# A change to a kernel

A Trainium2 kernel in raw Bass. Each change is traced through the code before it is run; then its result is given, and at the end why.

## The inputs

From the reference program:

~~~python
D_MODEL = 1024
BATCH = 1
SEQ = 512
DEPTH = 2
DEC_BATCH = 8
DEC_SEQ = 1
PAST_LEN = 1024
PAGE_SIZE = 128
DN_HEADS = 4
DN_DK = 128
DN_DV = 128
DN_CONV = 4
DN_CHUNK = 64
DA_HEADS = 4
DA_DH = 64
DA_DV = 2 * DA_DH
FFN_DIM = ((8 * D_MODEL // 3 + 127) // 128) * 128
PLE_DIM = 256
Q_BLOCK = 128
RMS_EPS = 1e-6
DN_QK = DN_HEADS * DN_DK
DN_V = DN_HEADS * DN_DV
DN_CONV_CH = 2 * DN_QK + DN_V
DA_QK = DA_HEADS * 2 * DA_DH
DA_V = DA_HEADS * DA_DV
IN_WIDTHS = (DN_CONV_CH, DN_V, DN_HEADS, DN_HEADS, DA_QK, DA_QK, DA_V, D_MODEL, D_MODEL)
D_IN = DN_CONV_CH + DN_V + 2 * DN_HEADS + 2 * DA_QK + DA_V + 2 * D_MODEL
kernel_name = "hybrid_deltanet_diffattn_macaron_step"
~~~

The reference program's inputs, by name, type and shape:

~~~text
x_prompt: float32 [1, 512, 1024]
x_sample: float32 [8, 1, 1024]
cache_k: float32 [2, 80, 128, 4, 128]
cache_v: float32 [2, 80, 128, 4, 128]
state_delta: float32 [2, 8, 4, 128, 128]
state_conv: float32 [2, 8, 3, 1536]
page_table: int32 [8, 8]
p_prompt: float32 [2, 1, 512, 256]
p_sample: float32 [2, 8, 1, 256]
norm_ffn1: float32 [2, 1024]
ffn1_w1: float32 [2, 1024, 2816]
ffn1_w3: float32 [2, 1024, 2816]
ffn1_w2: float32 [2, 2816, 1024]
norm_mix: float32 [2, 1024]
w_in: float32 [2, 1024, 5640]
dn_conv_w: float32 [2, 4, 1536]
dn_a_log: float32 [2, 4]
dn_dt_bias: float32 [2, 4]
dn_norm: float32 [2, 128]
da_lambda_q1: float32 [2, 64]
da_lambda_k1: float32 [2, 64]
da_lambda_q2: float32 [2, 64]
da_lambda_k2: float32 [2, 64]
da_norm: float32 [2, 128]
w_a: float32 [2, 512, 1024]
w_b: float32 [2, 512, 1024]
w_o: float32 [2, 1024, 1024]
norm_ffn2: float32 [2, 1024]
ffn2_w1: float32 [2, 1024, 2816]
ffn2_w3: float32 [2, 1024, 2816]
ffn2_w2: float32 [2, 2816, 1024]
norm_ple: float32 [2, 1024]
w_ple_gate: float32 [2, 1024, 1024]
w_ple: float32 [2, 256, 1024]
norm_final: float32 [1024]
~~~

## The kernel

This version passes the check below. Parts that the changes do not touch are left out, as marked.

~~~python
import math
from contextlib import ExitStack
import numpy as np
import concourse.bass as bass
from concourse import mybir
ALU = mybir.AluOpType
ACT = mybir.ActivationFunctionType
AXX = mybir.AxisListType.X
F32 = mybir.dt.float32
R32 = mybir.dt.float32r
I32 = mybir.dt.int32
P = 128
D = 1024
KD = D // P
# ... lines 15 to 18 left out
DEPTH = 2
# ... lines 20 to 40 left out
B_UP1, B_IN, B_GATE, B_O, B_UP2, B_PLE, NB = 0, 38, 52, 64, 68, 106, 112
# ... lines 42 to 107 left out
        self.sem, self.steps, self.iters, self.bias, self.count = sem, steps, iters, bias, 0
    def at(self, step, layer, i=0):
        n = len(self.steps)
        return layer * (self.iters * n) + i * n + (self.bias + self.steps.index(step) + 1)
# ... lines 112 to 118 left out
def hybrid_trunk(nc, A, O):
    ctx = ExitStack()
    with ctx:
        base = [(nc.sbuf_base + 31) // 32 * 32]
        def at(name, shape, dt, offset):
            return nc.alloc_sbuf_tensor_at(name, shape, dt, offset=offset)
# ... lines 125 to 170 left out
        ta = sb("ta", [P, 2, T])
# ... lines 172 to 180 left out
        accu = at("accu", [P, T], F32, tb_at + T * 4)
# ... lines 182 to 244 left out
        S, Sd, vn = hr.sb("S", [P, 2, H, P]), hr.sb("Sd", [P, H, P]), hr.sb("vn", [P, 2, 2 * P])
# ... lines 246 to 281 left out
        NH = 32
        NHS = 16
        FREE = 2
# ... lines 285 to 287 left out
        block_done = sem("block_done")
# ... lines 289 to 294 left out
        sq_ready = sem("sq_ready")
        acc_ready = sem("acc_ready")
# ... lines 297 to 368 left out
        n_pe = track("n_pe", " ".join(f"sum{k}" for k in range(8)))
# ... lines 370 to 405 left out
        def _(sp_):
            def load(L, n, p, src, cols=2048):
                sp_.wait_ge(split_done, L * NB + (n + 1))
# ... lines 409 to 418 left out
            def ffn(L, nb, up, down, hid):
                for n in range(0 if L or hid else 1, KF):
                    if n == 1:
                        sp_.wait_ge(block_done, L * NB + nb + FREE)
                    else:
                        sp_.wait_ge(split_done, L * NB + nb + (n or 1) + 1)
                    for q in range(2):
                        up_load(L, nb, up, n, q)
                for n in range(2 * KD):
                    sp_.wait_ge(split_done, L * NB + nb + KF + (n if n > 1 else 0) + 1)
# ... lines 429 to 433 left out
                    if hid and n == 1:
                        sp_.wait_ge(split_done, L * NB + nb + KF + FREE)
# ... lines 436 to 459 left out
            for L in range(DEPTH):
                ffn(L, 0, A["ffn1_up"], A["ffn1_down"], 0)
                seq(L, B_IN, B_IN + 2)
                sp_.wait_ge(evac, L * NE + (FREE + 30))
# ... lines 464 to 477 left out
                sp_.wait_ge(evac, L * NE + 42 + FREE)
                sp_.dma_start(O["kv"][L], U[:, U_K:U_K + 2 * H, :]).then_inc(kv_out, 16)
                sp_.wait_ge(block_done, L * NB + (B_GATE - 1 + FREE))
                for t in range(2):
                    cache_pages(sp_, A["cache_k"], L, t, known)
                sp_.wait_ge(split_done, L * NB + (B_GATE - 1 + FREE))
                state_load(L, 1)
                sp_.wait_ge(block_done, L * NB + (B_GATE + FREE))
# ... lines 486 to 516 left out
                for n in range(2):
                    load(L, B_PLE + n, n, A["w_ple"][L, n], cols=1024)
                for n in range(4):
                    load(L, B_PLE + 2 + n, n % 2, A["w_ple_gate"][L, n])
# ... lines 521 to 556 left out
        def _(pe):
            def product(slot, cols, ks, ms, rh, rl, bank, starts=True, stops=True, before=None, k0=0, at=0, done=block_done):
# ... lines 559 to 571 left out
            def split_ready(L, n):
                pe.wait_ge(split_done, L * NB + n + (FREE + 1))
            def banks_ready(L, u):
                pe.wait_ge(evac, L * NE + u + 1)
            def h_wait(L, nj):
                def wait(k):
                    pe.wait_ge(h_ready, L * NHS + (FREE + KD * (nj // 2) + k + 1))
# ... lines 579 to 587 left out
            def block_low(L, n, u, i, mid=None):
                split_ready(L, n)
                for m in range(2):
# ... lines 591 to 595 left out
                    elif i:
                        pe.wait_ge(evac, L * NE + u + FREE)
# ... lines 598 to 606 left out
                    last.then_inc(block_done if m else half_done, 1)
                    if m == 0 and mid:
                        mid()
            def norm_sum(L, nj):
                if L == 0 and nj == 0:
                    pe.wait_ge(loads, 16)
                pe.wait_ge(acc_ready, L * NH + KD * (nj + 1))
                if nj == 0:
                    for b, t in ((0, slice(0, 252)), (1, slice(252, 504)), (2, slice(504, T))):
                        last = nc.tensor.matmul(ps[:, b, HT:HT + t.stop - t.start], ones, accu[:, t], start=True, stop=True)
                    last.then_inc(sum_ready, 1)
                    return
                bank, a = (6, acc) if nj % 2 else (4, accu)
# ... lines 620 to 630 left out
            def up_waits(L, nb, ub, hid, n, f):
# ... lines 632 to 638 left out
                elif f == 4:
                    pe.wait_ge(split_done, n + (L * NB + nb + FREE + 1))
# ... lines 641 to 643 left out
            def up_product(p, f):
# ... lines 645 to 650 left out
                last.then_inc(block_done if f == 6 else up_form, 1)
# ... lines 652 to 657 left out
            def up_plain(L, nb, ub, hid, n, h, l, before=None):
# ... lines 659 to 661 left out
                for k in range(KD):
                    i, odd = divmod(k, 2)
                    if k == (0 if n else 1):
                        pe.wait_ge(split_done, n + (L * NB + nb + FREE + 1))
# ... lines 666 to 672 left out
                    for m, q in ((0, odd), (1, 3 - odd)):
# ... lines 674 to 679 left out
                        if k == KD - 1:
                            last.then_inc(block_done if m else up_form, 1 if m else 6)
            def ffn(L, nb, ub, nj, hid):
# ... lines 683 to 700 left out
                low = L * 2 * KF + hid * KF + FREE
# ... lines 702 to 704 left out
                for q in range(2):
                    for hf in range(2):
                        for j in range(4):
                            split_ready(L, nb + KF + 8 * q + 4 * hf + j)
                            if hf == 0:
                                pe.wait_ge(evac, L * NE + FREE + ub + (KF + j + 1 if q else KF - 1 + j // 2))
# ... lines 711 to 721 left out
            for L in range(DEPTH):
# ... lines 723 to 740 left out
                pe.wait_ge(evac, L * NE + (37 + FREE))
# ... lines 742 to 1088 left out
                def head_sum(k):
# ... lines 1090 to 1095 left out
                        last = nc.tensor.matmul(ps[:, 4 + 2 * (k % 2) + c, 0:HT], ones, tb[:, k % 2, c * HT:(c + 1) * HT],
                                                start=True, stop=True)
                    last.then_inc(n_pe.on(f"sum{k}", L), 1)
                def gate_mid(j):
                    head_sum(j)
                    if j == 0:
                        pe.wait_ge(q_dve.sem, q_dve.at("o", L))
                for j in range(8):
                    block_low(L, B_GATE + j, 44 + j, 8 + j, mid=lambda: gate_mid(j))
                pe.wait_ge(n_dve.sem, n_dve.at("yl3", L))
                pe.wait_ge(evac, L * NE + (52 + FREE))
                for t, (i, j) in enumerate(AB):
                    n = B_GATE + 8 + i
                    if j == 0:
                        split_ready(L, n)
                    elif i == 0:
                        pe.wait_ge(n_dve.sem, n_dve.at("yl7", L))
                    banks_ready(L, 52 + t)
                    product(n % 2, 256, 4, 2, Yh, Yl, 4 * (t % 2), k0=4 * j, at=1024 * j, done=block_done if j else a_done)
                for i in range(4):
                    block8(L, B_O + i, 60 + i, i % 2, None, rh=Mh, rl=Ml,
                           before=(lambda k: pe.wait_ge(g_dve.sem, g_dve.at(f"l{k // 2}", L))) if i == 0 else None)
                ffn(L, B_UP2, 64, 2, 1)
                pe.wait_ge(p_dve.sem, p_dve.at("lo", L))
                stand(pe, "pe")
                for i in range(4):
                    if i % 2 == 0:
                        split_ready(L, B_PLE + i // 2)
                    banks_ready(L, 94 + i)
                    product(i // 2, 512, 2, 2, PTh, PTl, 4 * (i % 2), at=256 * (i % 2), done=block_done if i % 2 else a_done)
                def ple_sum(k):
                    if k == 5:
                        banks_ready(L, 99)
                        norm_sum(L, 3)
                for i in range(4):
                    split_ready(L, B_PLE + 2 + i)
                    banks_ready(L, 98 + i)
                    if i == 1:
                        pe.wait_ge(rt_ready, L * NORMS + 4)
                    if i < 3:
                        product(i % 2, 256, KD, 2, Hh, Hl, 4 * (i % 2), before=None if i else ple_sum)
                    else:
                        product(1, 256, KD, 1, Hh, Hl, 4, done=ple_half)
                        if L + 1 < DEPTH:
                            product(1, 256, KD, 1, Hh, Hl, 6, at=P)
            for c in range(2):
                for k in range(KD):
                    o = k * 256 + P
                    h, l = whi[:, 1, o:o + P], wlo[:, 1, o:o + P]
                    for n, (w, x) in enumerate(((h, Hh), (h, Hl), (l, Hh))):
                        last = nc.tensor.matmul(ps[:, 6 + c, 0:HT], w, x[:, k, c * HT:(c + 1) * HT],
                                                start=k == 0 and n == 0, stop=k == KD - 1 and n == 2)
                last.then_inc(half_product, 1)
            for c in range(2):
                pe.wait_ge(half_evac2, c + 1)
                pe.wait_ge(acc_ready, DEPTH * NH - 1)
                nc.tensor.matmul(ps[:, 6 + c, 0:HT], ones, accu[:, c * HT:(c + 1) * HT], start=True, stop=False)
                pe.wait_ge(half_sq, c + 1)
                nc.tensor.matmul(ps[:, 6 + c, 0:HT], ones, ta[:, 1, c * HT:(c + 1) * HT], start=False, stop=True
                                 ).then_inc(half_sum, 1)
        def split_chunk_act(act, L, nj, m, par, ready):
            ready()
            act.wait_ge(h_ready, L * NHS + KD * (nj // 2) + m + 1)
            nc.scalar.activation(ta[:, par, :], Xc(m), ACT.Square).then_inc(sq_ready, 1)
            nc.scalar.activation(col(Hh, m), Xc(m), ACT.Copy, scale=gain(L, nj, m)).then_inc(hh_ready, 1)
        def split_chunk_dve(dve, L, nj, m, par):
            dve.drain()
            dve.wait_ge(sq_ready, L * NH + KD * nj + m + 1)
            nc.vector.tensor_tensor(acc[:, :], acc[:, :], ta[:, par, :], ALU.add).then_inc(acc_ready, 1)
            dve.wait_ge(hh_ready, L * NHS + KD * (nj // 2) + m + 1)
            nc.vector.scalar_tensor_tensor(out=col(Hl, m), in0=Xc(m), scalar=gain(L, nj, m), in1=col(Hh, m).bitcast(F32),
                                           op0=ALU.mult, op1=ALU.subtract).then_inc(h_ready, 1)
        def col(t, m):
            return t[:, bass.ds(m, 1), :].rearrange("p o t -> p (o t)")
        def Xc(m):
            return col(X, m)
        def at_s(x, s):
            return x[:, :, bass.ds(s, 1)].rearrange("p h o -> p (h o)")
        def gain(L, nj, m):
            return gains[:, bass.ds((L * NORMS + nj) * KD + m, 1)]
        def raw_act(act, L, nj, hid, m):
            i = m // 2
            if m % 2:
                nx = nc.scalar.activation(XR[:, 1:3, i, :], halves(X[:, m, :]), ACT.Copy, scale=gain(L, nj, m))
            else:
                nc.scalar.activation(XT[hid][:, 0, i, :], X[:, m, 0:HT], ACT.Copy, scale=gain(L, nj, m))
                nx = nc.scalar.activation(XR[:, 0, i, :], X[:, m, HT:T], ACT.Copy, scale=gain(L, nj, m))
            nx.then_inc(hx_hraw, 1)
        def raw_dve(dve, L, nj, hid, m):
            i = m // 2
            dve.wait_ge(hx_hraw, 8 * (2 * L + hid) + m + 1)
            def less(out, x, hi):
                return nc.vector.scalar_tensor_tensor(out=out, in0=x, scalar=gain(L, nj, m), in1=hi.bitcast(F32),
                                                      op0=ALU.mult, op1=ALU.subtract)
            if m % 2:
                nx = less(XR[:, 4:6, i, :], halves(X[:, m, :]), XR[:, 1:3, i, :])
            else:
                less(XT[hid][:, 1, i, :], X[:, m, 0:HT], XT[hid][:, 0, i, :])
                nx = less(XR[:, 3, i, :], X[:, m, HT:T], XR[:, 0, i, :])
            nx.then_inc(hx_raw, 1)
        def square_act(act, L, nj, m):
            if m > 1:
                act.wait_ge(acc_ready, L * NH + KD * nj + m - 1)
            nc.scalar.activation(ta[:, m % 2, :], X[:, m, :], ACT.Square).then_inc(sq_ready, 1)
        def square_dve(dve, L, nj, m):
            dve.wait_ge(sq_ready, L * NH + KD * nj + m + 1)
            nc.vector.tensor_tensor(accu[:, :], accu[:, :], ta[:, m % 2, :], ALU.add).then_inc(acc_ready, 1)
            dve.drain()
        def staged(L, hid, i):
            return SS[i][:, :, :] if L and not hid and i < 3 else HS0[:, 4:8, i, :]
# ... lines 1206 to 1231 left out
        def _(act):
            def A_(out, in_, func, **kw):
                return nc.scalar.activation(out, in_, func, **kw)
            def hi(L, n, p, i_half, cols=2048):
                act.wait_ge(block_done, L * NB + n + 1)
                act.wait_ge(raw_ready[p], L * (NB // 2 * 32) + i_half * 32 + 32)
# ... lines 1238 to 1245 left out
            def x_ready(L, u):
                return lambda: act.wait_ge(evac, L * NE + u + (FREE + 1))
            def plain_high(L, nb, hid, n, q):
                w, to = plain_parts(hid, n, q, 0)
                if L or hid or n or q:
                    act.wait_ge(raw_ready[n % 2], (L * NB + nb + n) // 2 * 32 + 32)
                else:
                    act.wait_ge(w_load, 16)
                if n > 1:
                    act.wait_ge(block_done, L * NB + nb + n + 1)
                A_(to, w, ACT.Copy).then_inc(hi_done if q else up_hi, 1 if q else 2)
            def up_high(L, nb, hid, n, g):
                if n == plain(L, hid):
                    act.wait_ge(block_done, L * NB + nb + (2 if n == 1 else n + 1))
                elif g == 2:
                    act.wait_ge(block_done, L * NB + nb + n - 1 + FREE + 1)
# ... lines 1262 to 1276 left out
            def up_silu(L, hid, n):
                act.wait_ge(ta_ready, up_first(L, hid) + n + 1)
                A_(ta[:, n % 2, :], ta[:, n % 2, :], ACT.Silu).then_inc(silu_done, 1)
# ... lines 1280 to 1282 left out
            def down_high(L, n, s, cols=11 * P):
                act.wait_ge(block_done, L * NB + n + 1)
                act.wait_ge(raw_ready[s % 2], (L * NB + n) // 2 * 32 + 32)
                A_(whi[:, s % 2, 0:cols], rawd[s % 2][:, :], ACT.Copy).then_inc(hi_done, 1)
            def ffn(L, nb, ub, nj, hid):
# ... lines 1288 to 1349 left out
                if hid:
                    for p in range(2):
                        hi(L, B_PLE + 2 + p, p, B_PLE // 2 + 1)
# ... lines 1353 to 1368 left out
            for L in range(DEPTH):
                ffn(L, 0, 0, 0, 0)
                with act.Fori(0, 3) as i:
                    for p in range(2):
                        hi(L, 40 + 2 * i + p, p, i + 20)
                        for q in range(2):
                            act.wait_ge(cv_ready, L * NCONV + (4 * i + 2 * p + q) + 1)
                            A_(U[:, bass.ds(4 * i + 2 * p + q, 1), 0:SEQ].rearrange("p o t -> p (o t)"), ta[:, q, 0:SEQ],
# ... lines 1377 to 1388 left out
                def l2_root(i, p):
# ... lines 1390 to 1392 left out
                    A_(halves(ta[:, p, :]), pair(4), ACT.Sqrt, bias=eps).then_inc(l_act.sem, 1)
# ... lines 1394 to 1527 left out
                def head_square(k):
                    if k > 1:
                        act.wait_ge(n_pe.sem, n_pe.at(f"sum{k - 2}", L))
# ... lines 1531 to 1536 left out
                def head_root(k):
                    act.wait_ge(n_pe.sem, n_pe.at(f"sum{k}", L))
                    if k > 1:
                        act.wait_ge(n_dve.sem, n_dve.at(f"y{k - 2}", L))
                    A_(halves(ta[:, k % 2, :]), pair(4 + 2 * (k % 2)), ACT.Sqrt, scale=1.0 / P, bias=eps).then_inc(n_act.on(f"rt{k}", L), 1)
# ... lines 1542 to 1545 left out
                for j in range(8):
# ... lines 1547 to 1550 left out
                    act.wait_ge(evac, L * NE + (44 + j) + (FREE + 1))
# ... lines 1552 to 1561 left out
                    x_ready(L, 60 + i)()
                    for m in (2 * i, 2 * i + 1):
                        raw_act(act, L, 2, 1, m)
                    for m in (2 * i, 2 * i + 1):
                        square_act(act, L, 2, m)
                    if i < 3:
                        form_scaled(act, L, 2, 1, i)
                        form_high(act, L, 1, i)
                    if i == 2:
                        for q in range(2):
                            plain_high(L, B_UP2, 1, 0, q)
                ffn(L, B_UP2, 64, 2, 1)
                for i in range(3):
                    if i < 2:
                        hi(L, B_PLE + 4 + i, i % 2, B_PLE // 2 + 2 + i // 2)
                    act.wait_ge(evac, L * NE + (98 + i) + (FREE + 1))
                    A_(pg[:, i % 2, :, :], pg[:, i % 2, :, :], ACT.Sigmoid).then_inc(e_act.sem, 1)
                    act.wait_ge(e_dve.sem, e_dve.at("x", L, i))
                    if L + 1 < DEPTH:
                        for m in (2 * i, 2 * i + 1):
                            raw_act(act, L + 1, 0, 0, m)
                    for q in range(2):
                        if i:
                            act.wait_ge(acc_ready, L * NH + KD * 4 + 2 * i + q - 1)
                        A_(ta[:, q, :], Xc(2 * i + q), ACT.Square).then_inc(sq_ready, 1)
                    if L + 1 < DEPTH:
                        form_scaled(act, L + 1, 0, 0, i)
                        if i == 1:
                            for q in range(2):
                                plain_high(L + 1, 0, 0, 0, q)
                act.wait_ge(pg_ready, L + 1)
                A_(pg[:, 1, 0, :], pg[:, 1, 0, :], ACT.Sigmoid).then_inc(sg_ready, 1)
                act.wait_ge(x_ready6, L + 1)
                if L + 1 < DEPTH:
                    raw_act(act, L + 1, 0, 0, 6)
                act.wait_ge(acc_ready, L * NH + KD * 4 + 5)
                A_(ta[:, 0, :], Xc(6), ACT.Square).then_inc(sq_ready, 1)
                if L + 1 < DEPTH:
                    act.wait_ge(evac, L * NE + 101 + (FREE + 1))
                    A_(pg[:, 1, 1, :], pg[:, 1, 1, :], ACT.Sigmoid).then_inc(e_act.sem, 1)
                    act.wait_ge(e_dve.sem, e_dve.at("x", L, 3))
                    raw_act(act, L + 1, 0, 0, 7)
                    for q in range(2):
                        plain_high(L + 1, 0, 0, 1, q)
                    act.wait_ge(acc_ready, L * NH + KD * 4 + 6)
                    A_(ta[:, 1, :], Xc(7), ACT.Square).then_inc(sq_ready, 1)
            def gate_half(c):
                act.wait_ge(half_evac2, c + 1)
                A_(pg[:, 1, 1, c * HT:(c + 1) * HT], pg[:, 1, 1, c * HT:(c + 1) * HT], ACT.Sigmoid).then_inc(half_gate, 1)
            def square_half(c):
                act.wait_ge(half_x, c + 1)
                A_(ta[:, 1, c * HT:(c + 1) * HT], X[:, KD - 1, c * HT:(c + 1) * HT], ACT.Square).then_inc(half_sq, 1)
            def root_half(c):
                act.wait_ge(half_sum, c + 1)
                A_(R[:, c * HT:(c + 1) * HT], ps[:, 6 + c, 0:HT], ACT.Sqrt, scale=1.0 / D, bias=eps).then_inc(half_root, 1)
            act.wait_ge(acc_ready, DEPTH * NH - 2)
            gate_half(0)
            square_half(0)
            gate_half(1)
            square_half(1)
            root_half(0)
            root_half(1)
        @block.gpsimd
        def _(pool):
            for s_, v in ((split_done, FREE), (block_done, FREE), (evac, FREE), (h_ready, FREE), (gl_done, FREE), (cv_done, 2)):
                pool.sem_inc(s_, v)
            def lo(L, n, p, cols=2048):
                pool.wait_ge(hi_done, L * NB + n + 1)
                nc.gpsimd.tensor_tensor(wlo[:, p, 0:cols], raw[:, p, 0:cols], whi[:, p, 0:cols].bitcast(F32), ALU.subtract
                                        ).then_inc(split_done, 1)
            def blocks(L, n0, pairs, cols=2048):
                with pool.Fori(0, pairs) as i:
                    for p in range(2):
                        lo(L, n0 + 2 * i + p, p, cols)
            def gate_low(L, hid, n):
                pool.wait_ge(gh_done, up_first(L, hid) + n + 1)
                nc.gpsimd.tensor_tensor(Gl[:, n, :], G0[:, n, :], Gh[:, n, :].bitcast(F32), ALU.subtract
                                        ).then_inc(gl_done, 1)
# ... lines 1640 to 1645 stand in the diff
                nc.gpsimd.memset(qz[:, :], 0.0)
                nc.gpsimd.memset(qa[:, :, :], 0.0).then_inc(q_pool.on("qz", L), 1)
                blocks(L, 46, 3)
                def mask(l, G):
                    if l:
                        if l > 1:
                            pool.wait_ge(d_pe.sem, d_pe.at(f"w{l - 2}{G}" if l > 2 else f"t0{G}", L))
                    else:
                        pool.wait_ge(d_dve.sem, d_dve.at(f"nt{G}", L))
                    last = nc.gpsimd.tensor_tensor(flat(NTl[:, G, l % 2, :]), flat(NT[:, G, :]), rows(M_ML + CH * l), ALU.mult)
                    if l == 0:
                        pool.drain()
                        last = nc.gpsimd.tensor_tensor(flat(NTl[:, G, 0, :]), flat(NTl[:, G, 0, :]), rows(M_I64), ALU.add)
                    last.then_inc(d_pool.on(f"m{l}{G}", L), 1)
                def decay(b):
                    pool.wait_ge(s_dve.sem, s_dve.at(f"x{b}", L))
                    x = st[b][:, :, :].rearrange("p s (h c) -> p (s h) c", h=H)
                    nc.gpsimd.tensor_tensor(x, x, col4(sab[:, 0, 4 * b:4 * b + 4, :].rearrange("p s h -> p (s h)"))
                                            .broadcast_to([P, 4 * H, P]), ALU.mult).then_inc(s_pool.on(f"a{b}", L), 1)
                mask(0, 0)
                mask(0, 1)
                mask(1, 0)
                mask(1, 1)
                decay(0)
                for l in range(2, LV):
                    if l == LV - 1:
                        decay(1)
                    for G in range(2):
                        mask(l, G)
                pool.wait_ge(d_pe.sem, d_pe.at("w51", L))
                nc.gpsimd.memset(Pz[:, :, :], 0.0).then_inc(q_pool.on("pz", L), 1)
                for h in range(H):
                    if h > 1:
                        pool.wait_ge(a_dve.sem, a_dve.at(f"max{h - 2}3", L))
                    elif h:
                        pool.wait_ge(q_pe.sem, q_pe.at("p", L))
                    else:
# ... lines 1683 to 1689 stand in the diff
            def TT(out, a_, b_, op):
                return V.tensor_tensor(out, a_, b_, op)
            def done(L, n):
                dve.wait_ge(block_done, L * NB + n + (FREE + 1))
            def lo(L, n, p, cols=2048):
                dve.wait_ge(hi_done, L * NB + n + 1)
                TT(wlo[:, p, 0:cols], raw[:, p, 0:cols], whi[:, p, 0:cols].bitcast(F32), ALU.subtract).then_inc(split_done, 1)
            def norm_rec(L, nj):
                dve.wait_ge(rt_ready, L * NORMS + (nj + 1))
                V.reciprocal(R[:, :], R[:, :])
                dve.drain()
            def up_low(L, nb, hid, n, g):
                w = WF[n % 2]
                if g == 2:
                    dve.wait_ge(hi_done, L * NB + nb + n + 1)
                    TT(ULb[:, :, :], w[1][:, :, :], UHb[:, :, :].bitcast(F32), ALU.subtract).then_inc(split_done, 1)
                else:
                    dve.wait_ge(up_hi, 2 * (up_first(L, hid) + n) + g + 1)
                    TT(ULa[:, 2 * g:2 * g + 2, :], w[0][:, 2 * g:2 * g + 2, :], UHa[:, 2 * g:2 * g + 2, :].bitcast(F32), ALU.subtract
                       ).then_inc(up_lo, 1)
            def plain_low(L, nb, hid, n, q):
                (w, h), (w, l) = plain_parts(hid, n, q, 0), plain_parts(hid, n, q, 1)
                if q:
                    dve.wait_ge(hi_done, L * NB + nb + n + 1)
                else:
                    dve.wait_ge(up_hi, 2 * (up_first(L, hid) + n) + 2)
                TT(l, w, h.bitcast(F32), ALU.subtract
                   ).then_inc(split_done if q else up_lo, 1 if q else 2)
            def up_sums(L, nb, hid, n):
                w, v = WF[n % 2]
                dve.wait_ge(raw_ready[n % 2], (L * NB + nb + n) // 2 * 32 + 32)
                TT(w[:, 1, :], w[:, 0, :], v[:, 2, :], ALU.add).then_inc(up_sum, 1)
                dve.drain()
                TT(w[:, 3, :], w[:, 1, :], v[:, 0, :], ALU.add).then_inc(up_sum, 1)
                TT(v[:, 2, :], v[:, 2, :], v[:, 0, :], ALU.add)
                dve.drain()
                TT(v[:, 1, :], w[:, 3, :], w[:, 2, :], ALU.add).then_inc(up_sum, 1)
            def up_u(L, nb, hid, n):
                done(L, nb + n)
                TT(halves(ta[:, n % 2, :]), pair(4 * (n % 2)), halves(R[:, :]), ALU.mult).then_inc(ta_ready, 1)
            def up_v(L, hid, n):
                v = halves(tb[:, n % 2, :])
                if n < plain(L, hid):
                    V.tensor_scalar(v, pair(4 * (n % 2) + 2), -1.0, None, ALU.mult).then_inc(evac, 1)
                else:
                    dve.wait_ge(up_copy, 4 * formed(L, hid, n) + 4)
                    TT(v, pair(4 * (n % 2) + 2), v, ALU.add).then_inc(evac, 1)
            def up_g(L, hid, n):
                dve.drain()
                dve.wait_ge(silu_done, up_first(L, hid) + n + 1)
                TT(G0[:, n, :], tb[:, n % 2, :], ta[:, n % 2, :], ALU.mult).then_inc(g_ready, 1)
            def down_low(L, n, s):
                dve.wait_ge(hi_done, L * NB + n + 1)
                TT(wlo[:, s % 2, 0:11 * P], rawd[s % 2][:, :], whi[:, s % 2, 0:11 * P].bitcast(F32), ALU.subtract).then_inc(split_done, 1)
            def ffn(L, nb, ub, nj, hid):
# ... lines 1745 to 1785 left out
                for s in range(2 * KD):
# ... lines 1787 to 1790 left out
                    if s % 8 > 3:
# ... lines 1792 to 1794 left out
                        V.scalar_tensor_tensor(out=X[:, m, :], in0=dt[:, :], scalar=-0.5, in1=X[:, m, :],
                                               op0=ALU.mult, op1=ALU.add).then_inc(evac, 1)
# ... lines 1797 to 1811 left out
            V.memset(accu[:, :], 0.0)
# ... lines 1813 to 1820 left out
            for m in range(KD):
                square_dve(dve, 0, 0, m)
# ... lines 1823 to 1827 left out
            def lambdas():
# ... lines 1829 to 1831 left out
                TT(bcast[:, 0:2], bcast[:, 0:2], CC[:, C_LI:C_LI + 2], ALU.add)
            for L in range(DEPTH):
                ffn(L, 0, 0, 0, 0)
                with dve.Fori(0, 3) as i:
                    for p in range(2):
# ... lines 1837 to 1841 left out
                        for j in (3, 2, 1, 0):
                            o = 3 - j
                            for q in range(2):
                                u = col(U, c0 + q)
                                if j == 3:
                                    V.tensor_copy(rawtail[:, bass.ds(c0 + q, 1), :].rearrange("p o t -> p (o t)"), u[:, SEQ - 3:T])
                                    dve.wait_ge(cv_done, L * NCONV + c0 + (q + 1))
                                    V.tensor_scalar(ta[:, q, 0:SEQ], u[:, 0:SEQ], tap(j, c0 + q), None, ALU.mult)
                                else:
                                    last = V.scalar_tensor_tensor(out=ta[:, q, o:SEQ], in0=u[:, 0:SEQ - o], scalar=tap(j, c0 + q),
                                                                  in1=ta[:, q, o:SEQ], op0=ALU.mult, op1=ALU.add)
# ... lines 1853 to 1871 left out
                def l2_norms(i):
                    for p in range(2):
                        dve.wait_ge(l_act.sem, l_act.at(f"rt{p}", L, i))
                        V.reciprocal(ta[:, p, :], ta[:, p, :])
                        dve.drain()
                        V.scalar_tensor_tensor(out=U[:, i + 4 * p, :], in0=U[:, i + 4 * p, :], scalar=1.0 if p else P ** -0.5,
                                               in1=ta[:, p, :], op0=ALU.mult, op1=ALU.mult).then_inc(l_dve.sem, 1)
# ... lines 1879 to 1883 left out
                for j in range(3):
                    TT(ctmp[:, :, :], scin[:, :, j * NSEQ:(j + 1) * NSEQ], taps(j), ALU.mult)
                    dve.drain()
                    last = TT(csam[:, :, :], csam[:, :, :], ctmp[:, :, :], ALU.add)
# ... lines 1888 to 1901 left out
                TT(ax[:, :, :], bt[:, 1, :, :], rowb(1), ALU.add).then_inc(t_dve.on("ax", L), 1)
# ... lines 1903 to 1907 left out
                TT(gg[:, :, :], gg[:, :, :], sp[:, :, :], ALU.add)
# ... lines 1909 to 1979 left out
                def state_new(b):
# ... lines 1981 to 2000 left out
                    TT(U[:, 8:12, SEQ + 4 * b:SEQ + 4 * b + 4], ocol[:, :, :].rearrange("p s h -> p h s"), aq[:, :, 0:4], ALU.add
# ... lines 2002 to 2007 left out
                def state_add(b, s):
# ... lines 2009 to 2011 left out
                    TT(st[b][:, s, :], st[b][:, s, :], ps[:, 3, :], ALU.add).then_inc(s_dve.on(f"o{b}{s}", L), 1)
# ... lines 2013 to 2025 left out
                def scores(half):
                    dve.wait_ge(q_pe.sem, q_pe.at(f"k{8 * half + 7}", L))
                    last = TT(Es[:, half * SEQ:(half + 1) * SEQ], CM[:, M_BIAS + half * SEQ:M_BIAS + (half + 1) * SEQ], ps[:, 6, :], ALU.add)
# ... lines 2029 to 2037 left out
                def coefs():
                    dve.wait_ge(q_act.sem, q_act.at("exp", L))
                    TT(ls[:, :], ls[:, :], eo[:, :], ALU.add)
                    V.scalar_tensor_tensor(out=cf[:, :], in0=CM[:, M_MAP + 1:M_MAP + 2], scalar=nlam[:, 0:1],
                                           in1=CM[:, M_MAP:M_MAP + 1], op0=ALU.mult, op1=ALU.add)
# ... lines 2043 to 2056 left out
                def att_max(h, q):
# ... lines 2058 to 2065 left out
                    for m in range(2):
                        V.tensor_tensor_reduce(out=sc[:, q % 2, m, 0:n], in0=bias[h % 2][:, SEQ - n:SEQ], in1=ps[:, 4 + m, 0:n],
                                               scale=1.0, scalar=NEG, op0=ALU.add, op1=ALU.max, accum_out=mx[:, q % 2, m:m + 1])
                    dve.drain()
                    V.tensor_scalar(nm[:, q % 2, :], mx[:, q % 2, :], -SCALE, None, ALU.mult).then_inc(a_dve.on(f"max{h}{q}", L), 1)
                def att_probs(h, q):
# ... lines 2072 to 2078 left out
                    V.scalar_tensor_tensor(out=sc[:, j, 0, 0:n], in0=sc[:, j, 1, 0:n], scalar=rc[:, j, 1:2], in1=sc[:, j, 0, 0:n],
                                           op0=ALU.mult, op1=ALU.add).then_inc(a_dve.on(f"attn{h}{q}", L), 1)
# ... lines 2081 to 2085 left out
                def scan_state(n):
# ... lines 2087 to 2090 left out
                    if n:
                        last = TT(new, sd, ds, ALU.add)
# ... lines 2093 to 2167 left out
                        if i % 2:
                            scan_state(i // 2)
                        else:
                            scan_new(i // 2)
                dve.wait_ge(q_pe.sem, q_pe.at("v13", L))
                dve.wait_ge(split_done, L * NB + (B_GATE + FREE))
                lo(L, B_GATE, 0)
                for m in range(KD):
                    dve.wait_ge(hg_done, L * KD + m + 1)
                    if m == 0:
                        dve.wait_ge(d_pe.sem, d_pe.at("o3", L))
                    V.scalar_tensor_tensor(out=Hl[:, m, :], in0=X[:, m, :], scalar=gain(L, 1, m), in1=Hh[:, m, :].bitcast(F32),
                                           op0=ALU.mult, op1=ALU.subtract).then_inc(hl_done, 1)
                dve.wait_ge(q_pe.sem, q_pe.at("v15", L))
                lo(L, B_GATE + 1, 1)
                dve.wait_ge(q_pe.sem, q_pe.at("so", L))
                TT(aq[:, :, :], U[:, U_V:U_V + 4, SEQ:T], po[:, :, :].rearrange("p s h -> p h s"), ALU.mult)
                dve.drain()
                TT(U[:, U_Q:U_Q + 4, SEQ:T], aq[:, :, :], ps[:, 3, 0:32].rearrange("p (h s) -> p h s", h=H), ALU.add
                   ).then_inc(q_dve.on("o", L), 1)
                dve.wait_ge(kv_out, L * 16 + 16)
                dve.wait_ge(tail_out, L * 32 + 32)
                dve.wait_ge(s_out, L * 32 + 32)
                dve.wait_ge(st_out[1], L * 16 + 16)
                def gate_half(j, m):
                    if m:
                        done(L, B_GATE + j)
                    else:
                        dve.wait_ge(half_done, L * 16 + (9 + j))
                    TT(halves(sg[:, j % 2, 2 * (j // 2) + m, :]), pair(2 * m), halves(R[:, :]), ALU.mult
                       ).then_inc(evac if m else half_evac, 1)
                def head_norm(k):
                    y = U[:, 8 + k if k < 4 else U_Q + k - 4, :]
                    dve.wait_ge(n_act.sem, n_act.at(f"rt{k}", L))
                    V.reciprocal(ta[:, k % 2, :], ta[:, k % 2, :])
                    dve.drain()
                    last = V.scalar_tensor_tensor(out=y, in0=y, scalar=gains[:, 72 + L:73 + L] if k < 4 else gda[:, 0:1],
                                                  in1=ta[:, k % 2, :], op0=ALU.mult, op1=ALU.mult)
                    if k < 4:
                        dve.drain()
                        last = TT(y, y, U[:, U_Z + k, :], ALU.mult)
                    last.then_inc(n_dve.on(f"y{k}", L), 1)
                def head_low(k):
                    y = U[:, 8 + k if k < 4 else U_Q + k - 4, :]
                    dve.wait_ge(n_act.sem, n_act.at(f"yh{k}", L))
                    TT(Yl[:, k, :], y, Yh[:, k, :].bitcast(F32), ALU.subtract).then_inc(n_dve.on(f"yl{k}", L), 1)
                for j in range(8):
                    gate_half(j, 0)
                    if j:
                        head_low(j - 1)
                    gate_half(j, 1)
# ... lines 2219 to 2225 stand in the diff
                    else:
                        dve.wait_ge(a_done, L * 6 + (i + 1))
                    dve.wait_ge(g_act.sem, g_act.at(f"s{2 * i + j}", L))
                    for q in range(2):
                        x = sg[:, j, 2 * i + q, :]
                        last = TT(halves(x), pair(4 * (t % 2) + 2 * q), halves(x), ALU.mult)
                    last.then_inc(evac, 1)
                    if j:
                        dve.drain()
                        x = sg[:, 0, 2 * i:2 * i + 2, :]
                        TT(x, x, sg[:, 1, 2 * i:2 * i + 2, :], ALU.add).then_inc(g_dve.on(f"m{i}", L), 1)
                        lo(L, B_GATE + 10 + i, i % 2)
                        dve.wait_ge(g_act.sem, g_act.at(f"h{i}", L))
                        TT(Ml[:, 2 * i:2 * i + 2, :], x, Mh[:, 2 * i:2 * i + 2, :].bitcast(F32), ALU.subtract
                           ).then_inc(g_dve.on(f"l{i}", L), 1)
                for i in range(4):
                    done(L, B_O + i)
                    for q in range(2):
                        m = 2 * i + q
                        last = TT(halves(Xc(m)), pair(4 * (i % 2) + 2 * q), halves(Xc(m)), ALU.add)
                    last.then_inc(evac, 1)
                    if i < 2:
# ... lines 2248 to 2255 stand in the diff
                    if i == 2:
                        for q in range(2):
                            plain_low(L, B_UP2, 1, 0, q)
                ffn(L, B_UP2, 64, 2, 1)
                for i in range(4):
                    if i % 2:
                        done(L, B_PLE + i // 2)
                    else:
                        dve.wait_ge(a_done, L * 6 + 5 + i // 2)
                    for q in range(2):
                        last = V.tensor_copy(halves(pu[:, 2 * i + q, :]), pair(4 * (i % 2) + 2 * q))
                    last.then_inc(evac, 1)
# ... lines 2268 to 2279 stand in the diff
                        last = TT(halves(pg[:, i % 2, q, :]), pair(4 * (i % 2) + 2 * q), halves(R[:, :]), ALU.mult)
                    last.then_inc(evac, 1)
                    if i < 2:
                        lo(L, B_PLE + 4 + i, i % 2)
                    elif L + 1 < DEPTH:
                        for q in range(2):
                            plain_low(L + 1, 0, 0, 0, q)
                    dve.wait_ge(e_act.sem, e_act.at("s", L, i))
                    TT(pg[:, i % 2, :, :], pg[:, i % 2, :, :], pu[:, 2 * i:2 * i + 2, :], ALU.mult)
                    dve.drain()
                    TT(X[:, 2 * i:2 * i + 2, :], X[:, 2 * i:2 * i + 2, :], pg[:, i % 2, :, :], ALU.add).then_inc(e_dve.sem, 1)
                    dve.drain()
# ... lines 2292 to 2311 stand in the diff
                    TT(halves(pg[:, 1, 1, :]), pair(6), halves(R[:, :]), ALU.mult).then_inc(evac, 1)
                    form_sums(dve, L + 1, 0, 2)
                    dve.wait_ge(e_act.sem, e_act.at("s", L, 3))
# ... lines 2315 to 2325 stand in the diff
                TT(pg[:, 1, 1, t], ps[:, 6 + c, 0:HT], R[:, t], ALU.mult).then_inc(half_evac2, 1)
                dve.wait_ge(half_gate, c + 1)
                TT(pg[:, 1, 1, t], pg[:, 1, 1, t], pu[:, 7, t], ALU.mult)
                dve.drain()
                TT(X[:, KD - 1, t], X[:, KD - 1, t], pg[:, 1, 1, t], ALU.add).then_inc(half_x, 1)
            for c in range(2):
                dve.wait_ge(half_root, c + 1)
                V.reciprocal(R[:, c * HT:(c + 1) * HT], R[:, c * HT:(c + 1) * HT])
            dve.drain()
            for m in range(KD):
                V.scalar_tensor_tensor(out=yT[:, m, :], in0=X[:, m, :], scalar=gains[:, 64 + m:65 + m], in1=R[:, :],
                                       op0=ALU.mult, op1=ALU.mult).then_inc(y_ready, 1)
_CONST = dict(const_core=core_constants, const_mix=mixer_constants)
_OUTS = [
    ("y", (P, KD, T)), ("kv", (DEPTH, P, 2 * H, T)), ("delta_prompt", (DEPTH, 1, H, P, P)),
    ("conv_tail", (DEPTH, P, NCONV, 11)), ("conv_old", (DEPTH, P, NCONV, 2 * NSEQ)), ("delta_sample", (DEPTH, NSEQ, H, P, P)),
]
def up_blocks(w1, w3):
    w = np.stack([w.reshape(DEPTH, KD // 2, 2, P, KF, P) for w in (w1, w3)], axis=5).transpose(0, 4, 3, 2, 5, 1, 6)
    return np.stack([w[:, :, :, a, b] for a, b in ((0, 0), (1, 0), (1, 1), (0, 1))], axis=3).reshape(DEPTH, KF, P, 2048)
def down_blocks(w2):
    return w2.reshape(DEPTH, 2, 11, P, 2, 4, P).transpose(0, 4, 1, 5, 3, 2, 6).reshape(DEPTH, 2 * KD, P, 11 * P)
def col_blocks(w, k, cols):
    n = w.shape[2] // cols
    return w.reshape(DEPTH, k, P, n, cols).transpose(0, 3, 2, 1, 4).reshape(DEPTH, n, P, k * cols)
def features(x, k):
    return x.reshape(-1, k, P).transpose(2, 1, 0)
def layout(a):
    o = {}
    o["x"] = features(np.concatenate([a["x_prompt"][0], a["x_sample"][:, 0]], 0), KD)
    o["p"] = np.stack([features(np.concatenate([a["p_prompt"][l, 0], a["p_sample"][l, :, 0]], 0), 2) for l in range(DEPTH)])
    g = [a[n][l] for l in range(DEPTH) for n in ("norm_ffn1", "norm_mix", "norm_ffn2", "norm_ple")] + [a["norm_final"]]
    g = np.concatenate([x.reshape(KD, P) for x in g] + [a["dn_norm"], a["da_norm"]], 0)
    conv = a["dn_conv_w"].reshape(DEPTH * CONV * NCONV, P)
    lam = [a["da_lambda_" + n].reshape(-1) for n in ("q1", "q2", "k1", "k2")]
    both = np.stack([a["dn_a_log"], a["dn_dt_bias"]])
    halves = np.repeat(both.reshape(2, DEPTH, 1, H // 2, 2).repeat(8, 2).reshape(2 * DEPTH, 16, 2).transpose(2, 0, 1), CH, 0)
    whole = np.broadcast_to(both.reshape(1, 2 * DEPTH, H), (P, 2 * DEPTH, H))
    gate = np.concatenate([halves, whole], 2).reshape(P, 4 * NV)
    lam = np.broadcast_to(np.concatenate(lam), (P, 8 * HD))
    o["par"] = np.concatenate([g.T, conv.T, np.zeros((P, 2), np.float32), gate, lam], 1)
    o["state_conv"] = a["state_conv"].reshape(DEPTH, NSEQ, 3, NCONV, P).transpose(0, 4, 3, 2, 1).reshape(DEPTH, P, NCONV, 24)
    w = a["w_in"]
    o["w_in"] = col_blocks(np.concatenate([w[:, :, 0:IN_Z], w[:, :, IN_Q:IN_GA], w[:, :, IN_Z:IN_BA]], 2), KD, 256)
    o["w_ba"] = w[:, :, IN_BA:IN_BA + 32].reshape(DEPTH, KD, P, 32).transpose(0, 2, 1, 3)
    ga, gb = col_blocks(w[:, :, IN_GA:IN_GB], KD, 256), col_blocks(w[:, :, IN_GB:], KD, 256)
    o["w_gate"] = np.stack([ga, gb], 2).reshape(DEPTH, 8, P, 2048)
    o["w_ab"] = np.concatenate([col_blocks(a["w_a"], 4, 256), col_blocks(a["w_b"], 4, 256)], 3)
    o["w_o"] = col_blocks(a["w_o"], KD, 256)
    for n in ("ffn1", "ffn2"):
        o[n + "_up"] = up_blocks(a[n + "_w1"], a[n + "_w3"])
        o[n + "_down"] = down_blocks(a[n + "_w2"])
# ... lines 2378 to 2410 left out
~~~

## The check

Each version is built for the chip and then run in the instruction-level simulator with its race detector on. The run must end, and the outputs must be finite and agree with the reference within bounds. A version can fail by a data race, a semaphore race, a deadlock, NaN or inf, wrong values, a read of memory that it has not written, or a refusal by the build. The simulator fills memory that was never written with NaN and refuses most reads of bytes that still belong to an earlier tile.

## Change 1, to the kernel above

~~~diff
--- before.py
+++ after.py
@@ -1640,6 +1640,10 @@
             def ffn(L, nb, hid):
                 for n in range(KF):
                     gate_low(L, hid, n)
+            def square_pool(L, nj, m):
+                pool.wait_ge(sq_ready, L * NH + KD * nj + m + 1)
+                pool.drain()
+                nc.gpsimd.tensor_tensor(accu[:, :], accu[:, :], ta[:, m % 2, :], ALU.add).then_inc(acc_ready, 1)
             for L in range(DEPTH):
                 ffn(L, 0, 0)
                 pool.wait_ge(split_done, L * NB + (46 + FREE))
@@ -1683,7 +1687,15 @@
                         pool.wait_ge(d_dve.sem, d_dve.at("kc1", L))
                     nc.gpsimd.tensor_scalar(bias[h % 2][:, :], CM[:, M_DIST:M_DIST + SEQ], CC[:, C_SLOPE + h:C_SLOPE + h + 1], None, ALU.mult
                                             ).then_inc(a_pool.on(f"b{h}", L), 1)
+                pool.wait_ge(n_pe.sem, n_pe.at("sum7", L))
+                nc.gpsimd.memset(accu[:, :], 0.0)
+                for m in range(KD):
+                    square_pool(L, 2, m)
                 ffn(L, B_UP2, 1)
+                pool.wait_ge(block_done, L * NB + (B_PLE + 1 + FREE + 1))
+                nc.gpsimd.memset(accu[:, :], 0.0)
+                for m in range(KD if L + 1 < DEPTH else KD - 1):
+                    square_pool(L, 4, m)
         @block.vector
         def _(dve):
             V = nc.vector
@@ -2219,7 +2231,6 @@
                     head_norm(j)
                     lo(L, B_GATE + 2 + j, j % 2)
                 head_low(7)
-                V.memset(accu[:, :], 0.0)
                 for t, (i, j) in enumerate(AB):
                     if j:
                         done(L, B_GATE + 8 + i)
@@ -2248,8 +2259,6 @@
                         lo(L, B_O + 2 + i, i % 2)
                     for m in (2 * i, 2 * i + 1):
                         raw_dve(dve, L, 2, 1, m)
-                    for m in (2 * i, 2 * i + 1):
-                        square_dve(dve, L, 2, m)
                     if i < 3:
                         form_sums(dve, L, 1, i)
                         form_low(dve, L, 1, i)
@@ -2268,12 +2277,6 @@
                     if i % 2:
                         lo(L, B_PLE + 2 + i // 2, i // 2)
                 norm_rec(L, 3)
-                V.memset(accu[:, :], 0.0)
-                dve.drain()
-                def square_sum(m):
-                    dve.wait_ge(sq_ready, L * NH + KD * 4 + m + 1)
-                    TT(accu[:, :], accu[:, :], ta[:, m % 2, :], ALU.add).then_inc(acc_ready, 1)
-                    dve.drain()
                 for i in range(3):
                     done(L, B_PLE + 2 + i)
                     for q in range(2):
@@ -2292,20 +2295,14 @@
                     if L + 1 < DEPTH:
                         for m in (2 * i, 2 * i + 1):
                             raw_dve(dve, L + 1, 0, 0, m)
-                    if i < 2 or L + 1 == DEPTH:
-                        for q in range(2):
-                            square_sum(2 * i + q)
                     if i < 2 and L + 1 < DEPTH:
                         form_sums(dve, L + 1, 0, i)
                 dve.wait_ge(ple_half, L + 1)
                 TT(halves(pg[:, 1, 0, :]), pair(4), halves(R[:, :]), ALU.mult).then_inc(pg_ready, 1)
-                if L + 1 < DEPTH:
-                    square_sum(4)
                 dve.wait_ge(sg_ready, L + 1)
                 TT(pg[:, 1, 0, :], pg[:, 1, 0, :], pu[:, 6, :], ALU.mult)
                 dve.drain()
                 TT(X[:, 6, :], X[:, 6, :], pg[:, 1, 0, :], ALU.add).then_inc(x_ready6, 1)
-                square_sum(6 if L + 1 == DEPTH else 5)
                 if L + 1 < DEPTH:
                     raw_dve(dve, L + 1, 0, 0, 6)
                     done(L, B_PLE + 5)
@@ -2315,11 +2312,9 @@
                     TT(pg[:, 1, 1, :], pg[:, 1, 1, :], pu[:, 7, :], ALU.mult)
                     dve.drain()
                     TT(X[:, 7, :], X[:, 7, :], pg[:, 1, 1, :], ALU.add).then_inc(e_dve.sem, 1)
-                    square_sum(6)
                     raw_dve(dve, L + 1, 0, 0, 7)
                     for q in range(2):
                         plain_low(L + 1, 0, 0, 1, q)
-                    square_sum(7)
             for c in range(2):
                 t = slice(c * HT, (c + 1) * HT)
                 dve.wait_ge(half_product, c + 1)
~~~

### Trace

1. The hunks, in order.
   - Hunk 1 adds `square_pool`: Pool waits `sq_ready`, drains, adds `ta[:, m % 2, :]` into `accu` and increments `acc_ready`.
   - Hunk 2 adds, per layer, Pool waits on `n_pe` "sum7" and `block_done`, two memsets of `accu`, 8 adds for nj=2, and 8 (layer 0) or 7 (layer 1) adds for nj=4.
   - Hunk 3 removes the DVE memset of `accu` after `head_low(7)`.
   - Hunk 4 removes the DVE `square_dve(dve, L, 2, m)`.
   - Hunk 5 removes the DVE memset, its drain and `square_sum`.
   - Hunk 6 removes the calls `square_sum(2 * i + q)`, `(4)` and `(6 if L + 1 == DEPTH else 5)`.
   - Hunk 7 removes layer 0's `square_sum(6)` and `square_sum(7)`.

2. Operand legality. `ta`, `accu` and the memsets are fp32 `[P, T]` in SBUF, with no PSUM operand. The Trainium skill's GPSIMD page bars Pool from PSUM only. It also warns that Pool instructions are no barrier between Q7 cores; here each core reads and writes its own 16 partitions, and `pool.drain()` stands between the memset or previous add and the next add. This closes.

3. First memset. `accu = at("accu", [P, T], F32, tb_at + T * 4)` lies one T-row past `tb_at`, which fits `tb[:, 1, :]` if `tb` starts at `tb_at`. Can it hit the head sums? `head_sum(7)` reads `tb[:, 1, ...]` and then increments "sum7", for which Pool waits. The PE's earlier reads of `accu` for nj=0 precede that in PE order. PE does not need the Pool adds behind this memset to reach sum7, so no cycle arises. Closed.

4. Adds for nj=2, layer 0. The base is 16. Pool m=0 waits `sq_ready` 17 and raises `acc_ready` to 17; m=4 waits 21; m=7 waits 24 and raises it to 24. ACT's `square_act` waits `acc_ready` at `L * NH + KD * nj + m - 1`: m=2 waits 17, so the add of m=0 has read `ta[:, 0]`; m=7 waits 22, so m=5 is finished. The norm sum waits `L * NH + KD * (nj + 1)` = 24, all eight. Closed for the slots and the sum.

5. Who overwrites `ta` and `accu` afterwards? `up_u` writes `ta[:, n % 2, :]` using `R`, which `norm_rec` forms after `rt_ready`, following the sum over `accu`. Any later writer of `tb[:, 1]` that already had to come after PE's read of `accu` also comes after Pool's adds, since PE's read waits for count 24. The ffn bodies are left out, but no new exposure appears in the printed lines.

6. Mixed incrementers of `acc_ready`. DVE supplies nj=1 (to 16), Pool nj=2 (to 24), DVE nj=3 (to 32), Pool nj=4 (to 40 in layer 0). Can Pool's nj=4 increments overtake DVE's nj=3? Pool m=0 waits `sq_ready` 33. ACT's square for it follows `e_dve.at("x", L, i)`, which DVE raises after `norm_rec(L, 3)`, and that follows the nj=3 sum at 32. Closed.

7. Second memset. Pool waits `block_done` at `L * NB + (B_PLE + 1 + FREE + 1)`, the same value as `done(L, B_PLE + 1)`. PE read `accu` for nj=2 long before it. DVE's last `up_g` reads of `tb` feed `G0`; Pool's own `gate_low` waits through `gh_done` for those. Closed. The remaining printed squares in layer 0: ACT m=5 waits 32+4+1-1 = 36, so m=3 is finished; m=6 waits 37, m=4 finished; m=7 waits 38, m=5 finished. Layer 1's nj=0 sum waits 40. Closed.

8. Layer 1, nj=4. The base is 32+32 = 64. Pool's seven adds raise the count to 65 for m=0, 68 for m=3, 70 for m=5 and 71 for m=6. ACT before the square of m=6 executes `act.wait_ge(acc_ready, L * NH + KD * 4 + 5)` = 69, which proves only m=0..4. The final consumers use other constants: ACT `act.wait_ge(acc_ready, DEPTH * NH - 2)` = 62, and PE `pe.wait_ge(acc_ready, DEPTH * NH - 1)` = 63. Do these cover the adds? The count is already 64 after nj=3, so both thresholds are met before the first add of nj=4.

9. How were these waits sufficient before? DVE ran `square_sum(6)` before the final `for c in range(2)` loop, so DVE's `half_evac2` and `half_x` increments came after every add, each `square_sum` ending in `dve.drain()`. The order came from DVE, not from 62 or 63. Hunks 5 and 6 remove exactly that source.

10. PE's read now. PE waits `half_evac2` ≥ c+1 and 63, then reads `accu[:, c * HT:(c + 1) * HT]`. `half_evac2` comes from DVE's `TT(pg[:, 1, 1, t], ps[:, 6 + c, 0:HT], ...)`, which waits `half_product` from PE. PE's half products need weights and `Hh`/`Hl`, and no printed wait between DVE's `x_ready6` and that loop concerns Pool. Meanwhile Pool's m=6 add waits `sq_ready` 71, from ACT's square after `x_ready6`. Could DVE or PE be behind Pool in some other way? Up to DVE's last `half_evac2`, the surrounding printed DVE lines wait for `ple_half`, `sg_ready`, `half_product` and `half_gate`; `sg_ready` is an ACT increment made before the square of m=6. None implies 71. So the Pool write of `accu` for m=6 (and m=5) is unordered with PE's c=0 read. A late add would also leave m=6 out of the final norm.

11. A second unordered pair: `square_half(0)` on ACT waits `half_x` ≥ 1 and writes `ta[:, 1, 0:HT]`. Pool's m=5 add reads `ta[:, 1, :]` and completes at count 70. ACT has seen only 69 from step 8, and `half_x` is a DVE increment. Previously DVE's own order closed this. Now nothing printed does. `square_half(1)` touches the second half likewise.

12. Do the later waits rescue the sum? `half_sq` guards only the second matmul of each half, and ACT has no wait on 70 or 71 before it. No chain returns through Pool.

13. Weighing. Slot rotation, memset placement, legality and mixed increments all hold through layer 0 and in layer 1 until the tail. There the stale 62 and 63 no longer order Pool's last adds against ACT's write of `ta[:, 1]` or PE's read of `accu`. The missing order exists on every schedule, so the race detector should report it ahead of any value comparison. No deadlock is seen, since the waits are too weak rather than too strong. The forecast is a data race at the end of layer 1.

Verdict before the run: it fails with a data race (chance of passing: 4 in 100).

### Result

The version failed with a data race.

~~~text
RaceCondition: Single-core race (core 0)
READ(accu_83) without proper synchronization with prior op WRITE(accu_83) which is Pool instruction #186, but this READ is only synchronized with Pool instructions through #184.
Prior Instruction I-23514 :  PL TensorTensor out=[dt.float32@accu_83_set:[[520, 128], [1, 520]]] in=[dt.float32@accu_83_set:[[520, 128], [1, 520]], dt.float32@ta_76_set+520:[[1040, 128], [1, 520]]] op=AluOpType.add  update:S[acc_ready]++1
Current Instruction I-19682 :  PE Matmult wait:S[acc_ready]>=63 out=[dt.float32@ps_set+3072:[[4096, 128], [1, 260]]] in=[dt.float32@accu_83_set:[[520, 128], [1, 260]], dt.float32@CC_52_set+128:[[274, 128], [1, 128]]] start_tensor_calc=True stop_tensor_calc=False tile_size=(128, 128) tile_position=(0, 0) 
~~~

## Trying a fix

Step 10 found this: Pool #186 reads `ta_76_set+520`, the odd slot, so it is m=5's add, count 70. The PE read waits only for `acc_ready` 63; other ordering reaches Pool #184. PE needs 71, and step 11's ACT write needs 70 instead of 62.

~~~diff
--- before.py
+++ after.py
@@ -1149,5 +1149,5 @@
             for c in range(2):
                 pe.wait_ge(half_evac2, c + 1)
-                pe.wait_ge(acc_ready, DEPTH * NH - 1)
+                pe.wait_ge(acc_ready, DEPTH * NH + KD - 1)
                 nc.tensor.matmul(ps[:, 6 + c, 0:HT], ones, accu[:, c * HT:(c + 1) * HT], start=True, stop=False)
                 pe.wait_ge(half_sq, c + 1)
@@ -1615,5 +1615,5 @@
                 act.wait_ge(half_sum, c + 1)
                 A_(R[:, c * HT:(c + 1) * HT], ps[:, 6 + c, 0:HT], ACT.Sqrt, scale=1.0 / D, bias=eps).then_inc(half_root, 1)
-            act.wait_ge(acc_ready, DEPTH * NH - 2)
+            act.wait_ge(acc_ready, DEPTH * NH + KD - 2)
             gate_half(0)
             square_half(0)
~~~

PE now waits for 64 + 7 = 71, all seven adds, and ACT for 70, so m=5 has read `ta[:, 1, :]` before `square_half(0)` overwrites it. Pool reaches 71 from `sq_ready` 71, which ACT raises before its new wait, so no cycle appears. A wrong total would deadlock, but the printed counts give 71 exactly. A hidden fault in the short remaining tail is the main risk. Chance of passing: 91 in 100.

The patched version passed the check.

The run confirms that the two waits together clear the check; the patched version was not run on a chip. It cures the fault and keeps the adds on Pool. No run tested either hunk alone. The ACT wait also stands before `gate_half(0)`, which touches neither `ta` nor `accu`, so that overlap with the m=5 add is given up. "A wrong total would deadlock" holds only for one above 71; one too low would race.

## Why change 1 failed

By itself, a wait orders a consumer only after the increments that its threshold counts and the work that was already ordered before them. A threshold met before the first add orders none of them. DVE's later increments carry an order with Pool's adds only through what DVE has waited for, in the printed lines `sg_ready` and then `half_gate`, neither of which reaches the last adds.

In the kernel before the change DVE did the adds itself. `square_sum(6)` and its `dve.drain()` preceded DVE's `half_evac2` increment, so the weak wait did no work.

A chip is exposed too: the Trainium skill's architecture page says engines run in parallel and are ordered only by semaphores. A late add would drop squares from the final norm. Not run.

The trace in hindsight. Steps 8 to 10 decided it: the old thresholds against a count already past them, and the DVE order that the change removed.

Step 10 names m=6 and m=5. For c=0 the printed chain through `sg_ready` proves only 68, which is m=3. The message has the read ordered through Pool #184 and reports #186 alone.

Step 12 is false in saying that `half_sq` guards only the second matmul of each half. PE's wait for `half_sq` at c=0 also stands before the first matmul of c=1. It does not close the race, because ACT raises it having waited only for 69.

The second pair, step 11's `ta[:, 1]`, was not reported by the run. The patched version does not have it, because ACT waits for 70 there.

Step 3 assumed where `tb` starts, and step 5 leaned on ffn bodies that are left out. Steps 6 and 8 took from left-out lines that DVE makes the adds for nj=1 and nj=3, and the total of 71 in the fix rests on that too. The patched version's pass answers those doubts for the checker only.

To carry over. When accumulation moves from one engine to another, check every consumer's wait on its counter against the last add that the consumer depends on. Where the wait was met early and the old engine's program order did the work, raise the threshold or make sure that another chain gives the order.
